# A change to a kernel

A Trainium2 kernel in Tile for eight cores. Each change is traced through the code before it is run; then its result is given, and at the end why.

## The reference

~~~python
import math
import jax, jax.numpy as jnp
from jax import lax
import numpy as np
D_MODEL = 2048
BATCH = 1
SEQ = 512
DEPTH = 1
CHUNK = 64
Q_BLOCK = 128
HEAD_DIM = 128
D_MIX = D_MODEL
D_SB = D_MIX // 2
D_CH = D_MIX - D_SB
N_HEADS_SB = D_SB // HEAD_DIM
N_HEADS_CH = D_CH // HEAD_DIM
LEFT_CHUNKS = 8
BAND = LEFT_CHUNKS + 1
REL_CLIP = 256
N_REL = REL_CLIP + CHUNK
D_IN = 4 * D_SB + 4 * D_CH
NORM_EPS = 1e-6
NEG_BIG = -1e30
kernel_name = "hybrid_stickbreak_chunkband_trunk"
def rms_norm(x, g):
    xf = x.astype(jnp.float32)
    y = xf * lax.rsqrt(jnp.mean(xf * xf, axis=-1, keepdims=True) + NORM_EPS)
    return (y * g.astype(jnp.float32)).astype(x.dtype)
def split_heads(t, n_heads):
    b, s, _ = t.shape
    return t.reshape(b, s, n_heads, HEAD_DIM).transpose(0, 2, 1, 3)
def merge_heads(t):
    b, h, s, d = t.shape
    return t.transpose(0, 2, 1, 3).reshape(b, s, h * d)
def stick_breaking_attention(q, k, v):
    seq = q.shape[2]
    scale = q.shape[-1] ** -0.5
    outs = []
    for blk in range(seq // Q_BLOCK):
        t0 = blk * Q_BLOCK
        t1 = t0 + Q_BLOCK
        qb = q[:, :, t0:t1]
        kb = k[:, :, :t1]
        vb = v[:, :, :t1]
        z = jnp.einsum('bhtd,bhsd->bhts', qb, kb).astype(jnp.float32) * scale
        t_idx = jnp.arange(t0, t1)[:, None]
        s_idx = jnp.arange(t1)[None, :]
        causal = s_idx < t_idx
        log_stay = jnp.where(causal, jax.nn.log_sigmoid(-z), 0.0)
        after = lax.cumsum(log_stay, axis=3, reverse=True) - log_stay
        w = jnp.where(causal, jnp.exp(jax.nn.log_sigmoid(z) + after), 0.0)
        outs.append(jnp.einsum('bhts,bhsd->bhtd', w.astype(v.dtype), vb))
    return jnp.concatenate(outs, axis=2)
def chunk_band_attention(q, k, v, q_gain, k_gain, rel_table):
    b, h, seq, d = q.shape
    nc = seq // CHUNK
    q = rms_norm(q, q_gain)
    k = rms_norm(k, k_gain)
    qc = q.reshape(b, h, nc, CHUNK, d)
    pad = ((0, 0), (0, 0), (LEFT_CHUNKS * CHUNK, 0), (0, 0))
    kc = jnp.pad(k, pad).reshape(b, h, nc + LEFT_CHUNKS, CHUNK, d)
    vc = jnp.pad(v, pad).reshape(b, h, nc + LEFT_CHUNKS, CHUNK, d)
    band_idx = jnp.arange(nc)[:, None] + jnp.arange(BAND)[None, :]
    kband = kc[:, :, band_idx].reshape(b, h, nc, BAND * CHUNK, d)
    vband = vc[:, :, band_idx].reshape(b, h, nc, BAND * CHUNK, d)
    scores = jnp.einsum('bhcid,bhcpd->bhcip', qc, kband).astype(jnp.float32) * (d ** -0.5)
    i_pos = np.arange(CHUNK)[:, None]
    p_pos = np.arange(BAND * CHUNK)[None, :]
    dist = LEFT_CHUNKS * CHUNK + i_pos - p_pos
    rel_idx = np.clip(dist, -(CHUNK - 1), REL_CLIP) + (CHUNK - 1)
    bias = rel_table.astype(jnp.float32)[:, rel_idx]
    scores = scores + bias[None, :, None]
    valid = jnp.repeat(band_idx >= LEFT_CHUNKS, CHUNK, axis=1)
    scores = jnp.where(valid[None, None, :, None, :], scores, NEG_BIG)
    probs = jax.nn.softmax(scores, axis=-1)
    out = jnp.einsum('bhcip,bhcpd->bhcid', probs.astype(v.dtype), vband)
    return out.reshape(b, h, seq, d)
def setup_float32(seed: int = 0) -> dict:
    key = jax.random.key(0)
    ks = jax.random.split(key, 8)
    x = jax.random.normal(ks[0], (BATCH, SEQ, D_MODEL), jnp.float32)
    norm_g = 1.0 + 0.02 * jax.random.normal(ks[1], (DEPTH, D_MODEL), jnp.float32)
    w_in = jax.random.normal(ks[2], (DEPTH, D_MODEL, D_IN), jnp.float32) * D_MODEL ** -0.5
    q_norm_g = 1.0 + 0.02 * jax.random.normal(ks[3], (DEPTH, HEAD_DIM), jnp.float32)
    k_norm_g = 1.0 + 0.02 * jax.random.normal(ks[4], (DEPTH, HEAD_DIM), jnp.float32)
    rel_bias = 0.1 * jax.random.normal(ks[5], (DEPTH, N_HEADS_CH, N_REL), jnp.float32)
    w_out = jax.random.normal(ks[6], (DEPTH, D_MIX, D_MODEL), jnp.float32) * D_MIX ** -0.5
    return {"x": x, "norm_g": norm_g, "w_in": w_in, "q_norm_g": q_norm_g,
            "k_norm_g": k_norm_g, "rel_bias": rel_bias, "w_out": w_out}
def reference_float32(x, norm_g, w_in, q_norm_g, k_norm_g, rel_bias, w_out):
    splits = np.cumsum([D_SB, D_SB, D_SB, D_SB, D_CH, D_CH, D_CH])
    for layer in range(DEPTH):
        h = rms_norm(x, norm_g[layer])
        proj = jnp.einsum('bsd,de->bse', h, w_in[layer])
        qa, ka, va, ga, qb, kb, vb, gb = jnp.split(proj, splits, axis=-1)
        ya = stick_breaking_attention(split_heads(qa, N_HEADS_SB),
                                      split_heads(ka, N_HEADS_SB),
                                      split_heads(va, N_HEADS_SB))
        yb = chunk_band_attention(split_heads(qb, N_HEADS_CH),
                                  split_heads(kb, N_HEADS_CH),
                                  split_heads(vb, N_HEADS_CH),
                                  q_norm_g[layer], k_norm_g[layer], rel_bias[layer])
        mixed = jnp.concatenate([merge_heads(ya) * jax.nn.silu(ga),
                                 merge_heads(yb) * jax.nn.silu(gb)], axis=-1)
        x = x + jnp.einsum('bse,ed->bsd', mixed, w_out[layer])
    return x
_drawn_inputs = setup_float32
def setup_float32(seed=0):
    import zlib
    import numpy as np
    out = dict(_drawn_inputs(seed))
    spreads = {}
    factors = {'norm_g': 6.422, 'q_norm_g': 8.0, 'k_norm_g': 8.0, 'rel_bias': 8.0}
    for name, (base, spread) in spreads.items():
        noise = np.random.default_rng([zlib.crc32(name.encode()), seed]).standard_normal(out[name].shape)
        drawn = base * np.exp(spread * noise) if base else spread * noise
        out[name] = __import__('jax').numpy.asarray(drawn.astype(out[name].dtype))
    for name, factor in factors.items():
        out[name] = (out[name] * factor).astype(out[name].dtype)
    return out
def setup_inputs():
    return {k: jnp.asarray(v).astype(jnp.bfloat16) for k, v in setup_float32(0).items()}
def reference(**inputs):
    out = reference_float32(**{k: v.astype(jnp.float32) for k, v in inputs.items()})
    return jax.tree.map(lambda v: v.astype(jnp.bfloat16), out)
~~~

## The kernel

This version passes the check below.

~~~python
import math
import concourse.bass as bass
from concourse import mybir
from concourse.libnrt import (
    PhysicalAddress,
    get_dma_mask_from_physical,
    logical_to_physical_core_id,
)
BF = mybir.dt.bfloat16
F32 = mybir.dt.float32
F32R = mybir.dt.float32r
ALU = mybir.AluOpType
ACT = mybir.ActivationFunctionType
AX = mybir.AxisListType
ENG = mybir.EngineType
ALL = [list(range(8))]
EPS = 1e-6
SCALE = 128 ** -0.5
NEG = -1e30
QA, KA, VA, GA, QB, KB, VB, GB = range(8)
XCH = [(256 * c, 256) for c in range(8)]
ZOFF = {0: 0, 1: 512, 3: 896, 2: 1024}
def input_shard_spec():
    mesh = ("core_a", "core_b", "hbm")
    return {"w_out": (None, None, mesh), "rel_bias": (None, mesh, None)}
def kernel(tc, ins, outs):
    nc = tc.nc
    x, w_in, w_out = ins["x"], ins["w_in"], ins["w_out"]
    out = outs[0]
    def order(later, earlier):
        tc.add_manual_dep(
            later.ins,
            earlier.ins.name,
            mybir.DependencyInfo(mybir.DependencyClass.NoSync, mybir.DependencyReason.DATA),
            reason="one accumulation bank",
        )
    with (
        tc.sbuf_pool(name="c", bufs=1) as P,
        tc.sbuf_pool(name="rot", bufs=4) as R,
        tc.psum_pool(name="acc", bufs=3) as PA,
        tc.psum_pool(name="tr", bufs=2) as PT,
        tc.psum_pool(name="zz", bufs=1) as PZ,
        tc.tile_pool(name="dram", bufs=1, space=bass.MemoryType.DRAM) as PD,
    ):
        def bank(name):
            return PA.tile([128, 512], F32, name=name, tag="bank")
        def small(name, dt=F32):
            return PT.tile([128, 512], dt, name=name, tag="tr")
        ones_b = P.tile([128, 512], BF, name="ones_b")
        nc.vector.memset(ones_b[:], 1.0)
        ident = P.tile([128, 128], BF, name="ident")
        nc.gpsimd.affine_select(out=ident[:], in_=ones_b[:, :128], pattern=[[1, 128]], compare_op=ALU.is_equal, fill=0.0, base=0, channel_multiplier=-1)
        vecs = P.tile([18, 128], BF, name="vecs")
        xs = P.tile([128, 4, 2048], BF, name="xs")
        xv = x[0].rearrange("(tb p) d -> p tb d", p=128)
        def load_x(eng, c):
            o, n = XCH[c]
            eng.dma_start(out=xs[:, :, o:o + n], in_=xv[:, :, o:o + n])
        load_x(nc.scalar, 0)
        nc.scalar.dma_start(out=vecs[0:16, :], in_=ins["norm_g"][0].rearrange("(k p) -> k p", p=128))
        nc.scalar.preload_act_table_set("natural_log_exp_and_others")
        pid = nc.sync.partition_id()
        wv = w_in[0].rearrange("(k p) (s h c) -> p k s h c", p=128, s=8, h=8)
        wa = [P.tile([128, 3, 128], BF, name=f"wa{k}") for k in range(16)]
        wb = {s: P.tile([128, 16, 128], BF, name=f"wb{s}") for s in (KB, QB, GA, GB, VB)}
        def load_wa(k):
            nc.sync.dma_start(out=wa[k][:], in_=wv[:, k, 0:3, bass.ds(pid, 1), :].rearrange("p s o c -> p s (o c)"))
        load_wa(0)
        load_wa(1)
        for c in range(1, 8):
            load_x(nc.sync, c)
            load_wa(2 * c)
            load_wa(2 * c + 1)
        for s in (KB, QB, GA, GB, VB):
            nc.sync.dma_start(out=wb[s][:], in_=wv[:, :, s, bass.ds(pid, 1), :].rearrange("p k o c -> p k (o c)"))
        wo = P.tile([128, 16, 256], BF, name="wo")
        nc.sync.dma_start(out=wo[:], in_=w_out[0].rearrange("(k p) n -> p k n", p=128))
        xres = P.tile([128, 4, 256], BF, name="xres")
        nc.sync.dma_start(
            out=xres[:],
            in_=x[0].rearrange("(tb p) (r n) -> p tb r n", p=128, r=8)[:, :, bass.ds(pid, 1), :].rearrange("p t o n -> p t (o n)"),
        )
        row = P.tile([1, 768], BF, name="row")
        nc.gpsimd.dma_start(out=row[:, 64:384], in_=ins["rel_bias"][0])
        nc.gpsimd.dma_start(out=vecs[16:17, :], in_=ins["q_norm_g"][:, :])
        nc.gpsimd.dma_start(out=vecs[17:18, :], in_=ins["k_norm_g"][:, :])
        neg_b = P.tile([128, 128], BF, name="neg_b")
        nc.vector.memset(neg_b[:], -1.0)
        zero_b = P.tile([128, 128], BF, name="zero_b")
        nc.vector.memset(zero_b[:], 0.0)
        cst = P.tile([128, 2], F32, name="cst")
        nc.vector.memset(cst[:, 0:1], EPS)
        nc.vector.memset(cst[:, 1:2], math.log(EPS))
        anti = P.tile([128, 128], BF, name="anti")
        nc.gpsimd.affine_select(out=anti[:], in_=ones_b[:, :128], pattern=[[1, 128]], compare_op=ALU.is_equal, fill=0.0, base=-127, channel_multiplier=1)
        tri = P.tile([128, 128], BF, name="tri")
        nc.gpsimd.affine_select(out=tri[:], in_=neg_b[:], pattern=[[-1, 128]], compare_op=ALU.is_gt, fill=0.0, base=0, channel_multiplier=1)
        causal = P.tile([128, 128], BF, name="causal")
        nc.gpsimd.affine_select(out=causal[:], in_=zero_b[:], pattern=[[1, 128]], compare_op=ALU.is_gt, fill=NEG, base=0, channel_multiplier=-1)
        ident_r = P.tile([128, 128], F32R, name="ident_r")
        nc.vector.tensor_copy(ident_r[:], ident[:])
        nc.gpsimd.tensor_copy(row[:, 0:64], row[:, 64:128])
        nc.gpsimd.tensor_copy(row[:, 384:768], row[:, 383:384].to_broadcast([1, 384]))
        ext = PD.tile([1, 768], BF, name="ext")
        nc.gpsimd.dma_start(out=ext[:], in_=row[:])
        hank = P.tile([128, 512], BF, name="hank")
        e = ext[:]
        nc.gpsimd.dma_start(out=hank[:], in_=bass.AP(e.tensor, e.offset, [[1, 128], [1, 512]]))
        nc.gpsimd.memset(hank[0:64, 0:64], NEG)
        recv_sb = [P.tile([128, 8, 256], BF, name=f"recv_sb{h}") for h in range(2)]
        recv_ch = [P.tile([128, 8, 256], BF, name=f"recv_ch{h}") for h in range(2)]
        fin = [P.tile([128, 7, 256], BF, name=f"fin{t}") for t in range(4)]
        with (
            tc.collective(replica_groups=ALL, shared_outs=[*(r[:] for r in recv_sb + recv_ch), *(f[:] for f in fin)], sems=8) as cc,
            tc.manual_schedule(engines={ENG.PE, ENG.Activation, ENG.DVE}),
        ):
            mm = nc.tensor.matmul
            warm = small("warm")
            for n in (512, 512, 512, 512, 256):
                mm(warm[:, :n], lhsT=ones_b[:, :128], rhs=ones_b[:, :n], start=True, stop=True)
            gcol = P.tile([128, 18], F32, name="gcol")
            gps = small("gps", BF)
            nc.tensor.transpose(gps[:, 0:16], vecs[0:16, :], ident[0:16, 0:16])
            nc.vector.tensor_copy(gcol[:, 0:16], gps[:, 0:16])
            xg = [P.tile([128, 512], BF, name=f"xg{k}") for k in range(16)]
            pa_ps = PZ.tile([128, 1536], F32, name="pa_ps", tag="z")
            ka_ps, qa_ps = (pa_ps[:, i * 512:(i + 1) * 512] for i in range(2))
            va_ps = bank("va_ps")
            def xpose(k):
                tp = small(f"tp{k}", BF)
                for tb in range(4):
                    nc.tensor.transpose(tp[:, tb * 128:(tb + 1) * 128], xs[:, tb, k * 128:(k + 1) * 128], ident[:])
                nc.vector.tensor_scalar(out=xg[k][:], in0=tp[:], scalar1=gcol[:, k:k + 1], scalar2=None, op0=ALU.mult)
            def proj_a(k):
                st, sp = k == 0, k == 15
                mm(ka_ps, lhsT=wa[k][:, KA, :], rhs=xg[k][:], start=st, stop=sp)
                mm(qa_ps, lhsT=wa[k][:, QA, :], rhs=xg[k][:], start=st, stop=sp)
                first = None
                for tb in range(4):
                    sl = slice(tb * 128, (tb + 1) * 128)
                    m = mm(va_ps[:, sl], lhsT=xg[k][:, sl], rhs=wa[k][:, VA, :], start=st and tb == 0, stop=sp, skip_group_check=True)
                    if st and tb:
                        order(m, first)
                    first = first or m
            ssq = P.tile([128, 4, 8], F32, name="ssq")
            for c, (o, n) in enumerate(XCH):
                for tb in range(4):
                    junk = R.tile([128, 512], BF, name=f"junk{c}_{tb}", tag="junk")
                    nc.scalar.activation(out=junk[:, :n], in_=xs[:, tb, o:o + n], func=ACT.Square, accum_out=ssq[:, tb, c:c + 1])
            for k in range(14):
                xpose(k)
                if k:
                    proj_a(k - 1)
            ms = P.tile([128, 4], F32, name="ms")
            nc.vector.tensor_reduce(out=ms[:], in_=ssq[:], axis=AX.X, op=ALU.add)
            lnv = P.tile([128, 4], F32, name="lnv")
            nc.scalar.activation(out=lnv[:], in_=ms[:], func=ACT.Ln, scale=1.0 / 2048, bias=cst[:, 0:1])
            xpose(14)
            lhi = P.tile([128, 4], F32R, name="lhi")
            nc.vector.tensor_copy(lhi[:], lnv[:])
            llo = P.tile([128, 4], F32R, name="llo")
            nc.vector.tensor_tensor(out=llo[:], in0=lnv[:], in1=lhi[:], op=ALU.subtract)
            rstd = P.tile([128, 4], F32, name="rstd")
            nc.scalar.activation(out=rstd[:], in_=lnv[:], func=ACT.Exp, scale=-0.5)
            proj_a(13)
            xpose(15)
            proj_a(14)
            rb_ps = small("rb_ps")
            first = None
            for tb in range(4):
                sl = slice(tb * 128, (tb + 1) * 128)
                for part in (lhi, llo):
                    m = mm(rb_ps[:, sl], lhsT=part[:, tb:tb + 1].to_broadcast([128, 128]), rhs=ident_r[:], start=first is None, stop=part is llo, skip_group_check=True)
                    if first is not None:
                        order(m, first)
                    first = m
            rstd_b = P.tile([128, 512], F32, name="rstd_b")
            nc.scalar.activation(out=rstd_b[:], in_=rb_ps[:], func=ACT.Exp, scale=-0.5)
            proj_a(15)
            acc = {}
            def proj_b(seg, ks):
                if seg not in acc:
                    acc[seg] = bank(f"acc{seg}")
                for k in ks:
                    mm(acc[seg][:], lhsT=wb[seg][:, k, :], rhs=xg[k][:], start=k == 0, stop=k == 15)
            gps2 = small("gps2", BF)
            nc.tensor.transpose(gps2[:, 0:18], vecs[:], ident[0:18, 0:18])
            ka = P.tile([128, 512], F32R, name="ka")
            nc.vector.tensor_tensor(out=ka[:], in0=ka_ps, in1=rstd_b[:], op=ALU.mult)
            qa = P.tile([128, 512], F32R, name="qa")
            nc.vector.scalar_tensor_tensor(out=qa[:], in0=qa_ps, scalar=SCALE, in1=rstd_b[:], op0=ALU.mult, op1=ALU.mult)
            va = P.tile([128, 4, 128], BF, name="va")
            for tb in range(4):
                nc.scalar.activation(out=va[:, tb, :], in_=va_ps[:, tb * 128:(tb + 1) * 128], func=ACT.Copy, scale=rstd[:, tb:tb + 1])
            eps_b = P.tile([128, 512], F32, name="eps_b")
            nc.scalar.activation(out=eps_b[:], in_=rb_ps[:], func=ACT.Exp, bias=cst[:, 1:2])
            nc.vector.tensor_scalar(out=gcol[:, 16:17], in0=gps2[:, 16:17], scalar1=SCALE, scalar2=None, op0=ALU.mult)
            nc.vector.tensor_copy(gcol[:, 17:18], gps2[:, 17:18])
            sq, ss, rr, nrm = {}, {}, {}, {}
            def hn_square(seg):
                sq[seg] = P.tile([128, 512], BF, name=f"sq{seg}")
                nc.scalar.activation(out=sq[seg][:], in_=acc[seg][:], func=ACT.Square)
            def hn_sum(seg):
                ss[seg] = small(f"ss{seg}")
                mm(ss[seg][:], lhsT=ones_b[:, :128], rhs=sq[seg][:], start=True, stop=True)
            def hn_mean(seg):
                rr[seg] = P.tile([128, 512], F32, name=f"rr{seg}")
                nc.vector.scalar_tensor_tensor(out=rr[seg][:], in0=ss[seg][:], scalar=1.0 / 128, in1=eps_b[:], op0=ALU.mult, op1=ALU.add)
            def hn_rsqrt(seg):
                nc.scalar.activation(out=rr[seg][:], in_=rr[seg][:], func=ACT.Ln)
                nc.scalar.activation(out=rr[seg][:], in_=rr[seg][:], func=ACT.Exp, scale=-0.5)
            def hn_scale(seg, col):
                nrm[seg] = P.tile([128, 512], F32R, name=f"n{seg}")
                nc.vector.scalar_tensor_tensor(out=nrm[seg][:], in0=acc[seg][:], scalar=gcol[:, col:col + 1], in1=rr[seg][:], op0=ALU.mult, op1=ALU.mult)
            gl, th, sg = {}, {}, {}
            def gate_scale(seg):
                gl[seg] = P.tile([128, 512], F32, name=f"gl{seg}")
                nc.vector.tensor_tensor(out=gl[seg][:], in0=acc[seg][:], in1=rstd_b[:], op=ALU.mult)
            def gate_tanh(seg):
                th[seg] = P.tile([128, 512], F32, name=f"th{seg}")
                nc.scalar.activation(out=th[seg][:], in_=gl[seg][:], func=ACT.Tanh, scale=0.5)
            def gate_mul(seg):
                sg[seg] = P.tile([128, 512], F32, name=f"sg{seg}")
                nc.vector.scalar_tensor_tensor(out=sg[seg][:], in0=th[seg][:], scalar=1.0, in1=gl[seg][:], op0=ALU.add, op1=ALU.mult)
            X, Y = slice(512, 1280), slice(0, 512)
            az = P.tile([128, 1280], F32, name="az")
            spt = P.tile([128, 1280], BF, name="spt")
            lst = P.tile([128, 1280], F32, name="lst")
            wt = P.tile([128, 1280], BF, name="wt")
            proj_b(KB, range(7))
            zt = PZ.tile([128, 1536], F32, name="zt", tag="z")
            for i in (3, 1, 2, 0):
                o, n = ZOFF[i], 512 - 128 * i
                mm(zt[:, o:o + n], lhsT=ka[:, i * 128:(i + 1) * 128], rhs=qa[:, i * 128:], start=True, stop=False, skip_group_check=True)
                mm(zt[:, o:o + 128], lhsT=ident[:], rhs=causal[:], start=False, stop=True, skip_group_check=True)
            for sl in (X, Y):
                nc.scalar.activation(out=az[:, sl], in_=zt[:, sl], func=ACT.Abs)
            for sl in (X, Y):
                nc.scalar.activation(out=az[:, sl], in_=az[:, sl], func=ACT.Exp, scale=-1.0)
            for sl in (X, Y):
                nc.scalar.activation(out=az[:, sl], in_=az[:, sl], func=ACT.Ln, bias=1.0)
                nc.vector.scalar_tensor_tensor(out=spt[:, sl], in0=zt[:, sl], scalar=0.0, in1=az[:, sl], op0=ALU.max, op1=ALU.add)
            proj_b(KB, range(7, 16))
            hn_square(KB)
            proj_b(QB, range(10))
            hn_sum(KB)
            for sl in (X, Y):
                nc.vector.scalar_tensor_tensor(out=lst[:, sl], in0=zt[:, sl], scalar=0.0, in1=az[:, sl], op0=ALU.min, op1=ALU.subtract)
            hn_mean(KB)
            proj_b(QB, range(10, 16))
            hn_square(QB)
            hn_rsqrt(KB)
            def after(i):
                o, n = ZOFF[i], 512 - 128 * i
                for j in range(i, 4):
                    oj = ZOFF[j]
                    mm(zt[:, o + (j - i) * 128:o + n], lhsT=(tri if j == i else neg_b)[:, :128], rhs=spt[:, oj:oj + 512 - 128 * j], start=j == i, stop=j == 3, skip_group_check=True)
            after(3)
            after(1)
            hn_sum(QB)
            hn_mean(QB)
            after(2)
            after(0)
            hn_scale(KB, 17)
            hn_rsqrt(QB)
            nc.vector.tensor_tensor(out=lst[:, X], in0=zt[:, X], in1=lst[:, X], op=ALU.add)
            hn_scale(QB, 16)
            nc.vector.tensor_tensor(out=lst[:, Y], in0=zt[:, Y], in1=lst[:, Y], op=ALU.add)
            nc.scalar.preload_act_table_set("exp_and_others")
            for sl in (X, Y):
                nc.scalar.activation(out=wt[:, sl], in_=lst[:, sl], func=ACT.Exp)
            proj_b(GA, range(10))
            kn, qn = nrm[KB], nrm[QB]
            s01, s2, s3 = small("s01"), small("s2"), bank("s3")
            sct = {0: s01[:, 0:128], 1: s01[:, 128:384], 2: s2[:, 0:384], 3: s3[:]}
            def scores(tb, prev=None):
                n, t = 128 * (tb + 1), sct[tb]
                m = mm(t, lhsT=qn[:, tb * 128:n], rhs=kn[:, :n], start=True, stop=False, skip_group_check=True)
                if prev is not None:
                    order(m, prev)
                for sb in range(tb + 1):
                    d = tb - sb
                    m = mm(t[:, sb * 128:(sb + 1) * 128], lhsT=hank[:, d * 128:(d + 1) * 128], rhs=anti[:], start=False, stop=sb == tb, skip_group_check=True)
                return m
            ps, nmax, den = {}, {}, {}
            def row_max(tb):
                nmax[tb] = P.tile([128, 1], F32, name=f"nmax{tb}")
                nc.vector.tensor_reduce(out=nmax[tb][:], in_=sct[tb], axis=AX.X, op=ALU.max, negate=True)
            def row_exp(tb):
                ps[tb] = P.tile([128, 128 * (tb + 1)], BF, name=f"p{tb}")
                den[tb] = P.tile([128, 1], F32, name=f"den{tb}")
                nc.scalar.activation(out=ps[tb][:], in_=sct[tb], func=ACT.Exp, bias=nmax[tb][:], accum_out=den[tb][:])
            def row_div(tb):
                nc.vector.reciprocal(den[tb][:], den[tb][:])
                nc.vector.tensor_scalar(out=ps[tb][:], in0=ps[tb][:], scalar1=den[tb][:], scalar2=None, op0=ALU.mult)
            scores(3)
            scores(2)
            scores(1, scores(0))
            for tb in (3, 2, 0, 1):
                row_max(tb)
            for tb in (3, 2, 0, 1):
                row_exp(tb)
            row_div(3)
            proj_b(GA, range(10, 15))
            ya = PZ.tile([128, 1536], F32, name="ya", tag="z")
            for i in range(4):
                mm(ya[:, i * 128:512], lhsT=va[:, i, :], rhs=wt[:, ZOFF[i]:ZOFF[i] + 512 - 128 * i], start=i == 0, stop=i == 3, skip_group_check=True)
            proj_b(GA, range(15, 16))
            gate_scale(GA)
            gate_tanh(GA)
            row_div(2)
            gate_mul(GA)
            proj_b(GB, range(0, 8))
            for h in range(2):
                sl = slice(h * 256, (h + 1) * 256)
                mixa = P.tile([128, 256], BF, name=f"mixa{h}")
                nc.vector.scalar_tensor_tensor(out=mixa[:], in0=ya[:, sl], scalar=0.5, in1=sg[GA][:, sl], op0=ALU.mult, op1=ALU.mult)
                cc.remote_dma_broadcast_einops(recv_sb[h][:], mixa[:], remote_sem=cc.sems[h], repeat="R p f -> S p R f")
                cc.wait_inc(cc.sems[h], 16, acquire=[recv_sb[h][:]])
            row_div(0)
            row_div(1)
            pT = {}
            def p_xpose(tb):
                tp = small(f"ptp{tb}", BF)
                n = 128 * (tb + 1)
                for sb in range(tb + 1):
                    nc.tensor.transpose(tp[:, sb * 128:(sb + 1) * 128], ps[tb][:, sb * 128:(sb + 1) * 128], ident[:])
                q = P.tile([128, n], BF, name=f"pT{tb}")
                nc.vector.tensor_copy(q[:], tp[:, :n])
                pT[tb] = q
            p_xpose(3)
            proj_b(GB, range(8, 10))
            p_xpose(2)
            proj_b(GB, range(10, 12))
            p_xpose(0)
            proj_b(GB, range(12, 14))
            p_xpose(1)
            proj_b(GB, range(14, 16))
            gate_scale(GB)
            gate_tanh(GB)
            gate_mul(GB)
            vb = [P.tile([128, 128], BF, name=f"vb{tb}") for tb in range(4)]
            def v_proj(tb):
                vps = bank(f"vb_ps{tb}")
                for k in range(16):
                    mm(vps[:, :128], lhsT=xg[k][:, tb * 128:(tb + 1) * 128], rhs=wb[VB][:, k, :], start=k == 0, stop=k == 15)
                nc.scalar.activation(out=vb[tb][:], in_=vps[:, :128], func=ACT.Copy, scale=rstd[:, tb:tb + 1])
            def mix_b(h):
                yps = small(f"yb_ps{h}")
                prev = None
                for tb in (2 * h, 2 * h + 1):
                    for sb in range(tb + 1):
                        o = tb % 2 * 128
                        m = mm(yps[:, o:o + 128], lhsT=vb[sb][:], rhs=pT[tb][:, sb * 128:(sb + 1) * 128], start=prev is None, stop=sb == tb, skip_group_check=True)
                        if prev is not None:
                            order(m, prev)
                        prev = m
                mb = P.tile([128, 256], BF, name=f"mb{h}")
                nc.vector.scalar_tensor_tensor(out=mb[:], in0=yps[:, :256], scalar=0.5, in1=sg[GB][:, h * 256:(h + 1) * 256], op0=ALU.mult, op1=ALU.mult)
                cc.remote_dma_broadcast_einops(recv_ch[h][:], mb[:], remote_sem=cc.sems[2 + h], repeat="R p f -> S p R f")
                cc.wait_inc(cc.sems[2 + h], 16, acquire=[recv_ch[h][:]])
            ops, ots = {}, []
            def out_a(tb):
                ops[tb] = bank(f"o_ps{tb}")
                o = tb % 2 * 128
                for r in range(8):
                    mm(ops[tb][:, :256], lhsT=recv_sb[tb // 2][:, r, o:o + 128], rhs=wo[:, r, :], start=r == 0, stop=False)
            def out_b(tb):
                o = tb % 2 * 128
                for r in range(8):
                    mm(ops[tb][:, :256], lhsT=recv_ch[tb // 2][:, r, o:o + 128], rhs=wo[:, 8 + r, :], start=False, stop=r == 7)
                ot = P.tile([128, 256], BF, name=f"ot{tb}")
                nc.vector.tensor_tensor(out=ot[:], in0=ops[tb][:, :256], in1=xres[:, tb, :], op=ALU.add)
                ots.append(ot)
            v_proj(0)
            v_proj(1)
            v_proj(2)
            mix_b(0)
            v_proj(3)
            out_a(0)
            mix_b(1)
            out_a(1)
            out_a(2)
            out_b(0)
            out_b(1)
            out_a(3)
            out_b(2)
            out_b(3)
            for arm in tc.SwitchCoreId([ENG.Pool], n=128):
                def phys(rank):
                    return logical_to_physical_core_id(arm.logical - arm.logical % 8 + rank, arm.node_id_4)
                me = arm.logical % 8
                dst = phys(0)
                if me:
                    pa = PhysicalAddress.from_phys(dst, node_id=arm.node_id_4)
                    for tb in range(4):
                        cc.remote_dma(
                            fin[tb][:, me - 1, :], ots[tb][:], remote_sem=cc.sems[4 + tb],
                            pid=pa.pnc, routing_id=pa.rid, dma_engine_mask=get_dma_mask_from_physical(phys(me), dst),
                        )
                else:
                    for tb in range(4):
                        inc = sum(bin(get_dma_mask_from_physical(phys(r), dst)).count("1") for r in range(1, 8))
                        cc.wait_inc(cc.sems[4 + tb], inc, acquire=[fin[tb][:]])
            with tc.If(pid == 0):
                for tb in range(4):
                    rows = slice(tb * 128, (tb + 1) * 128)
                    nc.sync.dma_start(out=out[0, rows, 0:256], in_=ots[tb][:])
                    nc.sync.dma_start(out=out[0, rows, 256:2048], in_=fin[tb][:].rearrange("p r n -> p (r n)"))
~~~

## The check

Each version is built for the chip and then run in the instruction-level simulator with its race detector on. The run must end, and the outputs must be finite and agree with the reference within bounds. A version can fail by a data race, a semaphore race, a deadlock, NaN or inf, wrong values, a read of memory that it has not written, or a refusal by the build. The simulator fills memory that was never written with NaN and refuses most reads of bytes that still belong to an earlier tile. Tile gives a tile its slot at its first write; tiles of one tag take their slots in the order in which the code first writes them, while other ready work may be reordered; a deadlock over slots is found when the kernel is built.

## Change 1, to the kernel above

~~~diff
--- before.py
+++ after.py
@@ -18,7 +18,7 @@
 SCALE = 128 ** -0.5
 NEG = -1e30
 QA, KA, VA, GA, QB, KB, VB, GB = range(8)
-XCH = [(256 * c, 256) for c in range(8)]
+XCH = [(256 * c, 256) for c in range(4)]
 ZOFF = {0: 0, 1: 512, 3: 896, 2: 1024}
 def input_shard_spec():
     mesh = ("core_a", "core_b", "hbm")
@@ -57,21 +57,34 @@
             o, n = XCH[c]
             eng.dma_start(out=xs[:, :, o:o + n], in_=xv[:, :, o:o + n])
         load_x(nc.scalar, 0)
+        load_x(nc.scalar, 1)
         nc.scalar.dma_start(out=vecs[0:16, :], in_=ins["norm_g"][0].rearrange("(k p) -> k p", p=128))
         nc.scalar.preload_act_table_set("natural_log_exp_and_others")
         pid = nc.sync.partition_id()
         wv = w_in[0].rearrange("(k p) (s h c) -> p k s h c", p=128, s=8, h=8)
-        wa = [P.tile([128, 3, 128], BF, name=f"wa{k}") for k in range(16)]
-        wb = {s: P.tile([128, 16, 128], BF, name=f"wb{s}") for s in (KB, QB, GA, GB, VB)}
+        wa = [P.tile([128, 4, 128], BF, name=f"wa{k}") for k in range(16)]
+        wb = {s: P.tile([128, 16, 128], BF, name=f"wb{s}") for s in (KB, QB, GB, VB)}
+        xo = P.tile([128, 4, 128], BF, name="xo")
         def load_wa(k):
-            nc.sync.dma_start(out=wa[k][:], in_=wv[:, k, 0:3, bass.ds(pid, 1), :].rearrange("p s o c -> p s (o c)"))
+            return nc.sync.dma_start(out=wa[k][:], in_=wv[:, k, 0:4, bass.ds(pid, 1), :].rearrange("p s o c -> p s (o c)"))
         load_wa(0)
+        nc.sync.dma_start(
+            out=xo[:],
+            in_=x[0].rearrange("(tb p) (k n) -> p tb k n", p=128, n=128)[:, :, bass.ds(pid + 8, 1), :].rearrange("p t o n -> p t (o n)"),
+        )
         load_wa(1)
-        for c in range(1, 8):
-            load_x(nc.sync, c)
-            load_wa(2 * c)
-            load_wa(2 * c + 1)
-        for s in (KB, QB, GA, GB, VB):
+        load_x(nc.sync, 2)
+        load_wa(2)
+        load_wa(3)
+        load_x(nc.sync, 3)
+        for k in range(4, 8):
+            load_wa(k)
+        held = load_wa(8)
+        for k in range(9, 16):
+            load_wa(k)
+        for k in range(0, 16, 4):
+            nc.sync.dma_start(out=wb[KB][:, k:k + 4, :], in_=wv[:, k:k + 4, KB, bass.ds(pid, 1), :].rearrange("p k o c -> p k (o c)"))
+        for s in (QB, GB, VB):
             nc.sync.dma_start(out=wb[s][:], in_=wv[:, :, s, bass.ds(pid, 1), :].rearrange("p k o c -> p k (o c)"))
         wo = P.tile([128, 16, 256], BF, name="wo")
         nc.sync.dma_start(out=wo[:], in_=w_out[0].rearrange("(k p) n -> p k n", p=128))
@@ -105,13 +118,13 @@
         nc.gpsimd.dma_start(out=ext[:], in_=row[:])
         hank = P.tile([128, 512], BF, name="hank")
         e = ext[:]
-        nc.gpsimd.dma_start(out=hank[:], in_=bass.AP(e.tensor, e.offset, [[1, 128], [1, 512]]))
-        nc.gpsimd.memset(hank[0:64, 0:64], NEG)
+        nc.sync.dma_start(out=hank[:], in_=bass.AP(e.tensor, e.offset, [[1, 128], [1, 512]]))
         recv_sb = [P.tile([128, 8, 256], BF, name=f"recv_sb{h}") for h in range(2)]
+        recv_x = P.tile([128, 8, 260], F32, name="recv_x")
         recv_ch = [P.tile([128, 8, 256], BF, name=f"recv_ch{h}") for h in range(2)]
         fin = [P.tile([128, 7, 256], BF, name=f"fin{t}") for t in range(4)]
         with (
-            tc.collective(replica_groups=ALL, shared_outs=[*(r[:] for r in recv_sb + recv_ch), *(f[:] for f in fin)], sems=8) as cc,
+            tc.collective(replica_groups=ALL, shared_outs=[recv_x[:], *(r[:] for r in recv_sb + recv_ch), *(f[:] for f in fin)], sems=9) as cc,
             tc.manual_schedule(engines={ENG.PE, ENG.Activation, ENG.DVE}),
         ):
             mm = nc.tensor.matmul
@@ -131,10 +144,12 @@
                 for tb in range(4):
                     nc.tensor.transpose(tp[:, tb * 128:(tb + 1) * 128], xs[:, tb, k * 128:(k + 1) * 128], ident[:])
                 nc.vector.tensor_scalar(out=xg[k][:], in0=tp[:], scalar1=gcol[:, k:k + 1], scalar2=None, op0=ALU.mult)
+            acc = {GA: bank("ga_ps")}
             def proj_a(k):
                 st, sp = k == 0, k == 15
                 mm(ka_ps, lhsT=wa[k][:, KA, :], rhs=xg[k][:], start=st, stop=sp)
                 mm(qa_ps, lhsT=wa[k][:, QA, :], rhs=xg[k][:], start=st, stop=sp)
+                mm(acc[GA][:], lhsT=wa[k][:, GA, :], rhs=xg[k][:], start=st, stop=sp)
                 first = None
                 for tb in range(4):
                     sl = slice(tb * 128, (tb + 1) * 128)
@@ -142,29 +157,51 @@
                     if st and tb:
                         order(m, first)
                     first = first or m
-            ssq = P.tile([128, 4, 8], F32, name="ssq")
-            for c, (o, n) in enumerate(XCH):
+            ssq = P.tile([128, 4, 4], F32, name="ssq")
+            xm = P.tile([128, 260], F32, name="xm")
+            ssm = xm[:, 256:260]
+            def squares(src, n, dst, name):
                 for tb in range(4):
-                    junk = R.tile([128, 512], BF, name=f"junk{c}_{tb}", tag="junk")
-                    nc.scalar.activation(out=junk[:, :n], in_=xs[:, tb, o:o + n], func=ACT.Square, accum_out=ssq[:, tb, c:c + 1])
-            for k in range(14):
+                    junk = R.tile([128, 256], BF, name=f"junk{name}_{tb}", tag="junk")
+                    nc.scalar.activation(out=junk[:, :n], in_=src[:, tb, :], func=ACT.Square, accum_out=dst[:, tb:tb + 1])
+            for c in (0, 1, None, 2, 3):
+                if c is None:
+                    squares(xo[:], 128, ssm, "o")
+                else:
+                    o, n = XCH[c]
+                    squares(xs[:, :, o:o + n], n, ssq[:, :, c], c)
+            xpose(0)
+            xpose(1)
+            proj_a(0)
+            tpo = small("tpo", BF)
+            for tb in range(4):
+                nc.tensor.transpose(tpo[:, tb * 128:(tb + 1) * 128], xo[:, tb, :], ident[:])
+            own = nc.vector.tensor_copy(xm[:, :256].bitcast(BF), tpo[:])
+            tc.add_manual_dep(
+                held.ins, own.ins.name, mybir.DependencyInfo(mybir.DependencyClass.Sync, mybir.DependencyReason.SCHED_ONLY), reason="the broadcast's turn on the queues"
+            )
+            cc.remote_dma_broadcast_einops(recv_x[:], xm[:], remote_sem=cc.sems[8], repeat="R p f -> S p R f")
+            cc.wait_inc(cc.sems[8], 16, acquire=[recv_x[:]])
+            for k in range(2, 8):
                 xpose(k)
-                if k:
-                    proj_a(k - 1)
-            ms = P.tile([128, 4], F32, name="ms")
-            nc.vector.tensor_reduce(out=ms[:], in_=ssq[:], axis=AX.X, op=ALU.add)
+                proj_a(k - 1)
+            proj_a(7)
+            for r in range(8):
+                nc.vector.tensor_scalar(out=xg[8 + r][:], in0=recv_x[:, r, :256].bitcast(BF), scalar1=gcol[:, 8 + r:9 + r], scalar2=None, op0=ALU.mult)
+            ms = P.tile([128, 2, 4], F32, name="ms")
+            nc.vector.tensor_reduce(out=ms[:, 0, :], in_=ssq[:], axis=AX.X, op=ALU.add)
+            nc.vector.tensor_reduce(out=ms[:, 1, :], in_=recv_x[:, :, 256:260].rearrange("p r t -> p t r"), axis=AX.X, op=ALU.add)
+            nc.vector.tensor_tensor(out=ms[:, 0, :], in0=ms[:, 0, :], in1=ms[:, 1, :], op=ALU.add)
             lnv = P.tile([128, 4], F32, name="lnv")
-            nc.scalar.activation(out=lnv[:], in_=ms[:], func=ACT.Ln, scale=1.0 / 2048, bias=cst[:, 0:1])
-            xpose(14)
+            nc.scalar.activation(out=lnv[:], in_=ms[:, 0, :], func=ACT.Ln, scale=1.0 / 2048, bias=cst[:, 0:1])
+            rstd = P.tile([128, 4], F32, name="rstd")
+            nc.scalar.activation(out=rstd[:], in_=lnv[:], func=ACT.Exp, scale=-0.5)
             lhi = P.tile([128, 4], F32R, name="lhi")
             nc.vector.tensor_copy(lhi[:], lnv[:])
             llo = P.tile([128, 4], F32R, name="llo")
             nc.vector.tensor_tensor(out=llo[:], in0=lnv[:], in1=lhi[:], op=ALU.subtract)
-            rstd = P.tile([128, 4], F32, name="rstd")
-            nc.scalar.activation(out=rstd[:], in_=lnv[:], func=ACT.Exp, scale=-0.5)
-            proj_a(13)
-            xpose(15)
-            proj_a(14)
+            for k in range(8, 13):
+                proj_a(k)
             rb_ps = small("rb_ps")
             first = None
             for tb in range(4):
@@ -176,15 +213,20 @@
                     first = m
             rstd_b = P.tile([128, 512], F32, name="rstd_b")
             nc.scalar.activation(out=rstd_b[:], in_=rb_ps[:], func=ACT.Exp, scale=-0.5)
-            proj_a(15)
-            acc = {}
+            gps2 = small("gps2", BF)
+            nc.tensor.transpose(gps2[:, 0:18], vecs[:], ident[0:18, 0:18])
+            nc.vector.tensor_scalar(out=gcol[:, 16:17], in0=gps2[:, 16:17], scalar1=SCALE, scalar2=None, op0=ALU.mult)
+            nc.vector.tensor_copy(gcol[:, 17:18], gps2[:, 17:18])
+            nc.vector.memset(hank[0:64, 0:64], NEG)
+            eps_b = P.tile([128, 512], F32, name="eps_b")
+            nc.scalar.activation(out=eps_b[:], in_=rb_ps[:], func=ACT.Exp, bias=cst[:, 1:2])
+            for k in range(13, 16):
+                proj_a(k)
             def proj_b(seg, ks):
                 if seg not in acc:
                     acc[seg] = bank(f"acc{seg}")
                 for k in ks:
                     mm(acc[seg][:], lhsT=wb[seg][:, k, :], rhs=xg[k][:], start=k == 0, stop=k == 15)
-            gps2 = small("gps2", BF)
-            nc.tensor.transpose(gps2[:, 0:18], vecs[:], ident[0:18, 0:18])
             ka = P.tile([128, 512], F32R, name="ka")
             nc.vector.tensor_tensor(out=ka[:], in0=ka_ps, in1=rstd_b[:], op=ALU.mult)
             qa = P.tile([128, 512], F32R, name="qa")
@@ -192,10 +234,6 @@
             va = P.tile([128, 4, 128], BF, name="va")
             for tb in range(4):
                 nc.scalar.activation(out=va[:, tb, :], in_=va_ps[:, tb * 128:(tb + 1) * 128], func=ACT.Copy, scale=rstd[:, tb:tb + 1])
-            eps_b = P.tile([128, 512], F32, name="eps_b")
-            nc.scalar.activation(out=eps_b[:], in_=rb_ps[:], func=ACT.Exp, bias=cst[:, 1:2])
-            nc.vector.tensor_scalar(out=gcol[:, 16:17], in0=gps2[:, 16:17], scalar1=SCALE, scalar2=None, op0=ALU.mult)
-            nc.vector.tensor_copy(gcol[:, 17:18], gps2[:, 17:18])
             sq, ss, rr, nrm = {}, {}, {}, {}
             def hn_square(seg):
                 sq[seg] = P.tile([128, 512], BF, name=f"sq{seg}")
@@ -227,7 +265,7 @@
             spt = P.tile([128, 1280], BF, name="spt")
             lst = P.tile([128, 1280], F32, name="lst")
             wt = P.tile([128, 1280], BF, name="wt")
-            proj_b(KB, range(7))
+            proj_b(KB, range(5))
             zt = PZ.tile([128, 1536], F32, name="zt", tag="z")
             for i in (3, 1, 2, 0):
                 o, n = ZOFF[i], 512 - 128 * i
@@ -239,37 +277,42 @@
                 nc.scalar.activation(out=az[:, sl], in_=az[:, sl], func=ACT.Exp, scale=-1.0)
             for sl in (X, Y):
                 nc.scalar.activation(out=az[:, sl], in_=az[:, sl], func=ACT.Ln, bias=1.0)
+            gate_scale(GA)
+            proj_b(KB, range(5, 16))
+            for sl in (X, Y):
                 nc.vector.scalar_tensor_tensor(out=spt[:, sl], in0=zt[:, sl], scalar=0.0, in1=az[:, sl], op0=ALU.max, op1=ALU.add)
-            proj_b(KB, range(7, 16))
+            for sl in (X, Y):
+                nc.vector.scalar_tensor_tensor(out=lst[:, sl], in0=zt[:, sl], scalar=0.0, in1=az[:, sl], op0=ALU.min, op1=ALU.subtract)
             hn_square(KB)
-            proj_b(QB, range(10))
+            proj_b(QB, range(8))
             hn_sum(KB)
-            for sl in (X, Y):
-                nc.vector.scalar_tensor_tensor(out=lst[:, sl], in0=zt[:, sl], scalar=0.0, in1=az[:, sl], op0=ALU.min, op1=ALU.subtract)
             hn_mean(KB)
-            proj_b(QB, range(10, 16))
-            hn_square(QB)
             hn_rsqrt(KB)
-            def after(i):
+            hn_scale(KB, 17)
+            proj_b(QB, range(8, 13))
+            for i in (3, 1, 2, 0):
                 o, n = ZOFF[i], 512 - 128 * i
                 for j in range(i, 4):
                     oj = ZOFF[j]
                     mm(zt[:, o + (j - i) * 128:o + n], lhsT=(tri if j == i else neg_b)[:, :128], rhs=spt[:, oj:oj + 512 - 128 * j], start=j == i, stop=j == 3, skip_group_check=True)
-            after(3)
-            after(1)
+            proj_b(QB, range(13, 16))
+            for sl in (X, Y):
+                nc.vector.tensor_tensor(out=lst[:, sl], in0=zt[:, sl], in1=lst[:, sl], op=ALU.add)
+            hn_square(QB)
+            for sl in (X, Y):
+                nc.scalar.activation(out=wt[:, sl], in_=lst[:, sl], func=ACT.Exp)
+            proj_b(GB, range(3))
             hn_sum(QB)
             hn_mean(QB)
-            after(2)
-            after(0)
-            hn_scale(KB, 17)
             hn_rsqrt(QB)
-            nc.vector.tensor_tensor(out=lst[:, X], in0=zt[:, X], in1=lst[:, X], op=ALU.add)
             hn_scale(QB, 16)
-            nc.vector.tensor_tensor(out=lst[:, Y], in0=zt[:, Y], in1=lst[:, Y], op=ALU.add)
             nc.scalar.preload_act_table_set("exp_and_others")
-            for sl in (X, Y):
-                nc.scalar.activation(out=wt[:, sl], in_=lst[:, sl], func=ACT.Exp)
-            proj_b(GA, range(10))
+            gate_tanh(GA)
+            proj_b(GB, range(3, 9))
+            ya = PZ.tile([128, 1536], F32, name="ya", tag="z")
+            for i in range(4):
+                mm(ya[:, i * 128:512], lhsT=va[:, i, :], rhs=wt[:, ZOFF[i]:ZOFF[i] + 512 - 128 * i], start=i == 0, stop=i == 3, skip_group_check=True)
+            proj_b(GB, range(9, 13))
             kn, qn = nrm[KB], nrm[QB]
             s01, s2, s3 = small("s01"), small("s2"), bank("s3")
             sct = {0: s01[:, 0:128], 1: s01[:, 128:384], 2: s2[:, 0:384], 3: s3[:]}
@@ -293,32 +336,24 @@
             def row_div(tb):
                 nc.vector.reciprocal(den[tb][:], den[tb][:])
                 nc.vector.tensor_scalar(out=ps[tb][:], in0=ps[tb][:], scalar1=den[tb][:], scalar2=None, op0=ALU.mult)
+            scores(1, scores(0))
+            scores(2)
             scores(3)
-            scores(2)
-            scores(1, scores(0))
-            for tb in (3, 2, 0, 1):
+            for tb in (1, 0, 2, 3):
                 row_max(tb)
-            for tb in (3, 2, 0, 1):
+            for tb in (1, 0, 2, 3):
                 row_exp(tb)
-            row_div(3)
-            proj_b(GA, range(10, 15))
-            ya = PZ.tile([128, 1536], F32, name="ya", tag="z")
-            for i in range(4):
-                mm(ya[:, i * 128:512], lhsT=va[:, i, :], rhs=wt[:, ZOFF[i]:ZOFF[i] + 512 - 128 * i], start=i == 0, stop=i == 3, skip_group_check=True)
-            proj_b(GA, range(15, 16))
-            gate_scale(GA)
-            gate_tanh(GA)
-            row_div(2)
             gate_mul(GA)
-            proj_b(GB, range(0, 8))
+            proj_b(GB, range(13, 16))
             for h in range(2):
                 sl = slice(h * 256, (h + 1) * 256)
                 mixa = P.tile([128, 256], BF, name=f"mixa{h}")
                 nc.vector.scalar_tensor_tensor(out=mixa[:], in0=ya[:, sl], scalar=0.5, in1=sg[GA][:, sl], op0=ALU.mult, op1=ALU.mult)
                 cc.remote_dma_broadcast_einops(recv_sb[h][:], mixa[:], remote_sem=cc.sems[h], repeat="R p f -> S p R f")
                 cc.wait_inc(cc.sems[h], 16, acquire=[recv_sb[h][:]])
+            row_div(1)
             row_div(0)
-            row_div(1)
+            gate_scale(GB)
             pT = {}
             def p_xpose(tb):
                 tp = small(f"ptp{tb}", BF)
@@ -328,17 +363,6 @@
                 q = P.tile([128, n], BF, name=f"pT{tb}")
                 nc.vector.tensor_copy(q[:], tp[:, :n])
                 pT[tb] = q
-            p_xpose(3)
-            proj_b(GB, range(8, 10))
-            p_xpose(2)
-            proj_b(GB, range(10, 12))
-            p_xpose(0)
-            proj_b(GB, range(12, 14))
-            p_xpose(1)
-            proj_b(GB, range(14, 16))
-            gate_scale(GB)
-            gate_tanh(GB)
-            gate_mul(GB)
             vb = [P.tile([128, 128], BF, name=f"vb{tb}") for tb in range(4)]
             def v_proj(tb):
                 vps = bank(f"vb_ps{tb}")
@@ -373,8 +397,16 @@
                 nc.vector.tensor_tensor(out=ot[:], in0=ops[tb][:, :256], in1=xres[:, tb, :], op=ALU.add)
                 ots.append(ot)
             v_proj(0)
+            gate_tanh(GB)
             v_proj(1)
+            p_xpose(1)
+            p_xpose(0)
+            row_div(2)
+            row_div(3)
+            gate_mul(GB)
             v_proj(2)
+            p_xpose(2)
+            p_xpose(3)
             mix_b(0)
             v_proj(3)
             out_a(0)
~~~

### Trace

1. Hunks in order.
- `XCH` drops to 4 chunks of 256, so `xs` is loaded only for columns 0..1023.
- Loads: chunk 1 goes on the scalar queue, `wa[k]` grows to 4 segments, GA leaves `wb`, `xo` [128,4,128] is new, `held = load_wa(8)`, and KB loads in four parts.
- The `hank` load moves to sync and its memset moves to Vector.
- `recv_x` [128,8,260] F32 joins the shared outputs, and `sems` becomes 9.
- `acc = {GA: bank("ga_ps")}` is made early, with a GA matmul in `proj_a`.
- The square sums are split into `ssq` and `ssm`. `tpo`, the `xm` broadcast and the edge from `own` to `held` are new.
- `xg[8..15]` come from `recv_x`, and `ms` becomes [128,2,4].
- `gps2`, `eps_b` and the gain columns move up. KB, QB, GB, scores, `ya` and row work are reordered.
- `p_xpose`, `gate_tanh(GB)` and `gate_mul(GB)` move in among the `v_proj` calls.

2. Who writes `xs` before it is read? Chunks 0..3 cover columns 0..1023. `xpose(k)` runs for 0, 1, then 2..7, and the last reads 896..1023. `squares` reads `xs[:, :, o:o + n]` for c = 0, 1, 2, 3. Nothing reads columns 1024 and up, so no unwritten byte is touched.

3. The other half of x. `xo` reads block `pid + 8` of 16, so rank 0 takes 1024..1151 and rank 7 takes 1920..2047. `tpo` holds the four transposes as [column, 512 tokens] in BF. `xm[:, :256].bitcast(BF)` is 512 elements, so the copy shapes match. `recv_x[:, r, :256]` then feeds `xg[8 + r]` with `gcol[:, 8 + r:9 + r]`: r = 0 gives k = 8, r = 3 gives 11, r = 7 gives 15. The rank index R agrees with pid, as `recv_sb[:, r]` against `wo[:, r]` already requires.

4. Is every byte of `xm` written before the broadcast? Columns 0..255 come from `own`, and 256..259 from four Square accumulations, tb = 0..3, through `ssm`. The broadcast reads `xm[:]`, so it depends on both engines, and Tile supplies those waits.

5. Mean square. `ssq` [128,4,4] reduced over c gives 1024 columns. `recv_x[:, :, 256:260]` rearranged to `p t r` and reduced over r gives 8×128 = 1024. The two are added, and Ln uses 1/2048. In both, the partition is the token within its block. The values agree.

6. Semaphore 8: nine semaphores give indices 0..8, and 4..7 remain for `fin`. The count of 16 matches the other eight-rank broadcasts of the passing code. How a broadcast divides its increments lies inside the builder, but nothing shown makes it depend on size. One broadcast and one wait use this semaphore, so no other increment can meet the wait.

7. Can `held` close a cycle? It waits on `own`, which is traced later. `own` needs `tpo`, hence `xo`, `ident` and a "tr" slot. On PE it follows `xpose(0)`, `xpose(1)`, `proj_a(0)`, needing `xs` chunk 0, `gcol` and `wa[0]`. On Vector it follows `xg[0]` and `xg[1]`. All those loads stand before `load_wa(8)` on sync or on scalar. The first reader of `wa[8]` is `proj_a(8)`, well after `tpo`. There is no cycle in the instructions. How the builder treats an edge to an instruction traced before the collective is not printed.

8. `hank`: `ext` is written from Pool, then read by `nc.sync.dma_start(out=hank[:] ...)`. The Trainium skill's DMA page says that two DMAs are ordered only by the completion semaphore, whichever queue they use, so the move loses no queue guarantee. The access uses `e.tensor`, the tile's own tensor, so the dependency is Tile's to track. The highest element is 127 + 511 = 638, below 768. The Vector memset follows in trace order and waits on that load, and the `scores` matmuls read after it. Vector stalls there, but no sync load ahead of `hank` waits on a later Vector instruction: only `held` waits on Vector, for the earlier `own`. It holds.

9. Tag "bank", three slots. First writes run ga, va, KB, QB, GB, s3, vb0..vb3, o0..o3. ga, va and KB fill them. QB takes va's after the four `va` activations; the `va` reads precede everything that Activation later waits for from QB. GB needs ga released: `gate_scale(GA)` is on Vector before `spt`, long before `proj_b(GB, range(3))`. s3 needs KB released, and `hn_scale(KB, 17)` is earlier. vb0 takes QB's after `hn_scale(QB, 16)`. For vb1 and vb2, GB's comes free after `gate_scale(GB)`, which needs only GB complete, and PE finishes GB before `v_proj(0)`, and s3's comes free after `row_exp(3)`. No wait points backwards.

10. Tag "tr", two slots: warm, gps, tp0, tp1, tpo, tp2..tp7, rb, gps2, ssKB, ssQB, s01, s2, ptp1, ptp0, ptp2, ptp3, yb0, yb1. At rb, tp6 and tp7 have been read by Vector. ssKB follows the reads of rb and gps2. s01 and s2 follow `hn_mean(KB)` and `hn_mean(QB)`. ptp1 needs s01 free, after `row_exp(1)` and `row_exp(0)`; ptp0 needs s2, after `row_exp(2)`. All are ahead on Activation.

11. Tag "z": pa_ps, then zt after `ka` and `qa`, then ya after both `lst` additions. The additions precede `hn_mean(QB)` on Vector and need only the triangular matmuls, issued before `proj_b(QB, range(13, 16))`. The single slot passes on cleanly.

12. Do accumulation bits survive? Bank 1 of zt holds groups 3 (896..1023) and 1 (512..895). Group 3 finishes before group 1's start, as the order (3, 1, 2, 0) gives. The skill's PSUM page says that a start clears bits, not data. For s01, `scores(1, scores(0))` completes group 0 first. GA has its own bank, with start only at k = 0. The triangular matmuls overwrite zt after `spt` and `lst` have read it.

13. Vector and Activation crossings late on. `gate_mul(GA)` needs the tanh, which precedes `row_exp`. `gate_tanh(GB)` follows the vb0 copy and needs `gate_scale(GB)`. Vector then runs copies ptp1, ptp0, `row_div(2)`, `row_div(3)`, `gate_mul(GB)`. PE reaches `p_xpose(2)` after `v_proj(2)`, with its inputs due. `mix_b(0)` uses vb0, vb1, pT0, pT1, all written. Ln in `hn_rsqrt(QB)` comes before the preload of `exp_and_others`, and only Exp, Tanh and Copy follow.

14. Legality and names. GA is index 3 of `wa`, within 0:4, and no `wb[GA]` read survives. `acc`, `gps2` and `eps_b` are defined before use. Vector operands start at partition 0, and only one PSUM tensor enters each instruction. `recv_x` adds 8320 bytes and `xm` 1040. Summing the printed tiles gives about 178 KiB per partition, far below the roughly 208 KiB limit.

15. Weighing: no fault followed to an end. The riskiest access is the read of `recv_x` into `xg[8 + r]`, closed by `cc.wait_inc(cc.sems[8], 16, acquire=[recv_x[:]])`. The main remaining doubt is the edge that holds `load_wa(8)` behind a later-traced copy, where a failure would be a deadlock at build. The forecast is a pass.

Verdict before the run: it passes the check (chance of passing: 80 in 100).

### Result

The version passed the check.

## Why change 1 passed

A near version produced NaN or inf:

~~~text
concourse.bass_interp.WorkerFailure: Worker process crashed during simulation: 1 (exit code 1), 3 (exit code 1)
Worker 1 raised bass_rust.NonfiniteError: xm_245 has 1 nan elements, 0.0015024038461538462%
(The other workers' errors are in this exception's `raised`, and on stderr.)
~~~

From that version to this one:

~~~diff
--- before.py
+++ after.py
@@ -121,5 +121,5 @@
         nc.sync.dma_start(out=hank[:], in_=bass.AP(e.tensor, e.offset, [[1, 128], [1, 512]]))
         recv_sb = [P.tile([128, 8, 256], BF, name=f"recv_sb{h}") for h in range(2)]
-        recv_x = P.tile([128, 8, 520], BF, name="recv_x")
+        recv_x = P.tile([128, 8, 260], F32, name="recv_x")
         recv_ch = [P.tile([128, 8, 256], BF, name=f"recv_ch{h}") for h in range(2)]
         fin = [P.tile([128, 7, 256], BF, name=f"fin{t}") for t in range(4)]
@@ -159,6 +159,6 @@
                     first = first or m
             ssq = P.tile([128, 4, 4], F32, name="ssq")
-            xm = P.tile([128, 520], BF, name="xm")
-            ssm = xm[:, 512:520].bitcast(F32)
+            xm = P.tile([128, 260], F32, name="xm")
+            ssm = xm[:, 256:260]
             def squares(src, n, dst, name):
                 for tb in range(4):
@@ -177,5 +177,5 @@
             for tb in range(4):
                 nc.tensor.transpose(tpo[:, tb * 128:(tb + 1) * 128], xo[:, tb, :], ident[:])
-            own = nc.vector.tensor_copy(xm[:, :512], tpo[:])
+            own = nc.vector.tensor_copy(xm[:, :256].bitcast(BF), tpo[:])
             tc.add_manual_dep(
                 held.ins, own.ins.name, mybir.DependencyInfo(mybir.DependencyClass.Sync, mybir.DependencyReason.SCHED_ONLY), reason="the broadcast's turn on the queues"
@@ -188,8 +188,8 @@
             proj_a(7)
             for r in range(8):
-                nc.vector.tensor_scalar(out=xg[8 + r][:], in0=recv_x[:, r, :512], scalar1=gcol[:, 8 + r:9 + r], scalar2=None, op0=ALU.mult)
+                nc.vector.tensor_scalar(out=xg[8 + r][:], in0=recv_x[:, r, :256].bitcast(BF), scalar1=gcol[:, 8 + r:9 + r], scalar2=None, op0=ALU.mult)
             ms = P.tile([128, 2, 4], F32, name="ms")
             nc.vector.tensor_reduce(out=ms[:, 0, :], in_=ssq[:], axis=AX.X, op=ALU.add)
-            nc.vector.tensor_reduce(out=ms[:, 1, :], in_=recv_x[:, :, 512:520].bitcast(F32).rearrange("p r t -> p t r"), axis=AX.X, op=ALU.add)
+            nc.vector.tensor_reduce(out=ms[:, 1, :], in_=recv_x[:, :, 256:260].rearrange("p r t -> p t r"), axis=AX.X, op=ALU.add)
             nc.vector.tensor_tensor(out=ms[:, 0, :], in0=ms[:, 0, :], in1=ms[:, 1, :], op=ALU.add)
             lnv = P.tile([128, 4], F32, name="lnv")
~~~

The riskiest place is `xm`, one buffer carrying 512 bfloat16 values of x and four fp32 square sums per partition. The line that keeps it right is `xm = P.tile([128, 260], F32, name="xm")`, with `ssm = xm[:, 256:260]`.

The near version declared `xm` as [128, 520] BF and wrote the sums through `.bitcast(F32)`. Its message counts 1 NaN among the elements of `xm`: 0.0015024038461538462% is 1/66560, and 128 × 520 = 66560. So the simulator judged the tile as bfloat16. The low 16 bits of an fp32 sum are arbitrary and can form an exponent of all ones, a NaN in that view. The message names no column, but the x values are finite and so is the upper half of a finite sum, which leaves a low half; the version that passed stores the same bytes.

Declared F32, the sums are judged as themselves. Each packed word takes its exponent from the upper bfloat16, which is finite, so the word is finite too. `recv_x` changed dtype alongside. The rule is that finiteness is judged in the dtype of the view through which an operand is read; the broadcast reads `xm[:]` with no bitcast, so here that is the declared dtype, which fits the message. The bytes stored are the same either way, so the near fault looks like a checker matter; a chip was not run.

The semaphore also holds: eight senders add 2 each, giving `cc.wait_inc(cc.sems[8], 16, acquire=[recv_x[:]])` its 16.

The trace in hindsight. The forecast was right. Step 4 came nearest to the fault: it closed which engines write `xm` and in which columns, but never asked how the packed dtypes are judged, and that is where the near version failed. Step 3 likewise took `.bitcast(BF)` as a matter of shape. Recounted: 8320 and 1040 bytes, 638 below 768, and a printed-tile total of about 178.2 KiB agree with the trace. Step 6 rested partly on the unseen builder; the settled 2 per sender confirms its 16. Step 7 left open the edge to an instruction traced before the collective; the pass settles that it builds and ends in the simulator.

To carry over. When a change packs two dtypes into one tile for a single transfer, check that every element is finite in the dtype of each view through which an instruction or a DMA reads it, which is the tile's declared dtype where the read takes no bitcast: the low halves of fp32 words seen as bfloat16 may be NaN, while a pair of finite bfloat16 seen as fp32 is not.
